# A change to a kernel

A Trainium2 kernel in Tile for eight cores. Each change is traced through the code before it is run; then its result is given, and at the end why.

## The inputs

From the reference program:

~~~python
D_MODEL = 1024
BATCH = 1
SEQ = 256
DEPTH = 2
D_FF = 2816
FFN_RESIDUAL = 0.5
SSD_HEADS = 16
SSD_HEAD_DIM = 64
D_SSM = SSD_HEADS * SSD_HEAD_DIM
SSD_GROUPS = 2
D_STATE = 128
CONV_WIDTH = 4
CHUNK = 128
CONV_CH = D_SSM + 2 * SSD_GROUPS * D_STATE
POOL_WINDOWS = (2, 4, 8, 16)
POOL_GROUP = 256
D_POOL = POOL_GROUP * len(POOL_WINDOWS)
IN_PROJ = D_SSM + CONV_CH + SSD_HEADS + D_POOL
D_MIX_EVEN = D_SSM + D_POOL
ATTN_HEADS = 16
ATTN_KV_HEADS = 4
ATTN_GROUP = ATTN_HEADS // ATTN_KV_HEADS
ATTN_HEAD_DIM = 64
WINDOW = 128
BLOCK = 128
QKV_DIM = (ATTN_HEADS + 2 * ATTN_KV_HEADS) * ATTN_HEAD_DIM
MEM_LEN = 256
MEM_HEADS = 4
MEM_HEAD_DIM = D_MODEL // MEM_HEADS
EPS = 1e-6
N_EVEN = (DEPTH + 1) // 2
N_ODD = DEPTH // 2
kernel_name = "hybrid_ssd_pool_swa_macaron_trunk"
~~~

The reference program's inputs, by name, type and shape, before any split over the cores:

~~~text
x: bfloat16 [1, 256, 1024]
mem: bfloat16 [1, 256, 1024]
mem_norm: bfloat16 [1024]
mem_wkv: bfloat16 [1024, 2048]
mem_knorm: bfloat16 [256]
ffn1_norm: bfloat16 [2, 1024]
ffn1_wi: bfloat16 [2, 1024, 5632]
ffn1_wo: bfloat16 [2, 2816, 1024]
mix_norm: bfloat16 [2, 1024]
ssd_in_proj: bfloat16 [1, 1024, 3600]
ssd_conv_w: bfloat16 [1, 4, 1536]
ssd_conv_b: bfloat16 [1, 1536]
ssd_dt_bias: bfloat16 [1, 16]
ssd_a_log: bfloat16 [1, 16]
ssd_d: bfloat16 [1, 16]
ssd_norm: bfloat16 [1, 1024]
pool_w: bfloat16 [1, 4, 256, 256]
pool_scale: bfloat16 [1, 1024]
even_out_proj: bfloat16 [1, 2048, 1024]
attn_wqkv: bfloat16 [1, 1024, 1536]
attn_bqkv: bfloat16 [1, 1536]
attn_qnorm: bfloat16 [1, 64]
attn_knorm: bfloat16 [1, 64]
attn_sinks: bfloat16 [1, 16]
attn_wo: bfloat16 [1, 1024, 1024]
attn_bo: bfloat16 [1, 1024]
xattn_norm: bfloat16 [2, 1024]
xattn_wq: bfloat16 [2, 1024, 1024]
xattn_qnorm: bfloat16 [2, 256]
xattn_wo: bfloat16 [2, 1024, 1024]
ffn2_norm: bfloat16 [2, 1024]
ffn2_wi: bfloat16 [2, 1024, 5632]
ffn2_wo: bfloat16 [2, 2816, 1024]
~~~

## The kernel

This version passes the check below. Parts that the changes do not touch are left out, as marked.

~~~python
import ml_dtypes
import numpy as np
import concourse.bass as bass
from concourse import mybir
BF = mybir.dt.bfloat16
HF = mybir.dt.float16
F32 = mybir.dt.float32
AF = mybir.ActivationFunctionType
OP = mybir.AluOpType
X_AX = mybir.AxisListType.X
GROUPS = [list(range(8))]
EPS = 1e-6
LOW = -41.0
ALL = ("core_a", "core_b", "hbm")
QUAD = ("core_a", "core_b")
def input_shard_spec():
    return {
        "ffn1_wo": (None, ALL, None),
        "ffn2_wo": (None, ALL, None),
        "ssd_dt_bias": (None, ALL),
        "ssd_a_log": (None, ALL),
        "ssd_d": (None, ALL),
        "ssd_norm": (None, ALL),
        "pool_w": (None, QUAD, "hbm", None),
        "pool_scale": (None, QUAD),
        "attn_sinks": (None, ALL),
        "attn_wo": (None, ALL, None),
        "xattn_wq": (None, None, QUAD),
        "xattn_wo": (None, ALL, None),
    }
def _tables():
    t = np.arange(128)
    ident = np.eye(128, dtype=np.float32)
# ... lines 34 to 57 left out
def kernel(tc, ins, outs):
    nc = tc.nc
    out = outs[0]
    sy, ve, ac, pe, gp = nc.sync, nc.vector, nc.scalar, nc.tensor, nc.gpsimd
# ... lines 62 to 70 left out
    with contextlib.ExitStack() as st:
        cp = st.enter_context(tc.sbuf_pool(name="const", bufs=1))
        wp = st.enter_context(tc.sbuf_pool(name="wts", bufs=1))
        ffp = st.enter_context(tc.sbuf_pool(name="ffw", bufs=3))
        xp = st.enter_context(tc.sbuf_pool(name="xch", bufs=1))
        kp = st.enter_context(tc.sbuf_pool(name="work", bufs=2))
        psA = st.enter_context(tc.psum_pool(name="psA", bufs=4))
        psO = st.enter_context(tc.psum_pool(name="psO", bufs=2))
        psR = st.enter_context(tc.psum_pool(name="psR", bufs=2))
        ac.preload_act_table_set("natural_log_exp_and_others")
        cbf = cp.tile([128, 160], BF, name="cbf")
        xin = [kp.tile([128, 1024], BF, name="xin") for _ in range(2)]
        cf = cp.tile([128, 272], F32, name="cf")
        G = cp.tile([80, 128], BF, name="G")
        ac.dma_start(out=xin[0][:], in_=ins["x"][0][0:128, :])
        ac.dma_start(out=cbf[:], in_=c_bf[:, :])
        for i, n in enumerate(("ffn1_norm", "mix_norm", "xattn_norm", "ffn2_norm")):
            ac.dma_start(out=G[16 * i : 16 * i + 16, :], in_=ins[n][:, :].rearrange("l (k p) -> (l k) p", p=128))
        ac.dma_start(out=G[64:72, :], in_=ins["mem_norm"][:].rearrange("(k p) -> k p", p=128))
        ac.dma_start(out=G[72:80, :], in_=ins["attn_bo"][0].rearrange("(k p) -> k p", p=128))
        ac.dma_start(out=xin[1][:], in_=ins["x"][0][128:256, :])
        ac.dma_start(out=cf[:], in_=c_f32[:, :])
        pid = sy.partition_id()
        wi_t, wo_t = {}, {}
        def load_wi(key, name, l, split=1, after=None):
            wi = ffp.tile([128, 2, 8, 352], BF, name="wi")
            gate(wi[0:1, 0, 0, 0:1], after)
            n = 8 // split
            for s in range(split):
                for g in range(2):
                    sy.dma_start(
                        out=wi[:, g, s * n : s * n + n, :],
                        in_=ins[name + "_wi"][l].rearrange("(k p) c -> p k c", p=128)[
                            :, s * n : s * n + n, bass.ds(pid * 352 + g * 2816, 352)
                        ],
                    )
            wi_t[key] = wi
        def load_wo(key, name, l, after=None):
            wo = ffp.tile([128, 3, 1024], BF, name="wo")
            gate(wo[0:1, 0, 0:1], after)
            src = ins[name + "_wo"][l]
            sy.dma_start(out=wo[:, 0:2, :], in_=src[0:256, :].rearrange("(k p) c -> p k c", p=128))
            sy.dma_start(out=wo[0:96, 2, :], in_=src[256:352, :])
            wo_t[key] = wo
        def gate(dst, after):
            if after is not None:
                ve.tensor_copy(dst, after)
        load_wi(0, "ffn1", 0, split=2)
        xo = kp.tile([32, 1024], BF, name="xo", tag="junk", bufs=1)
        for h in range(2):
            sy.dma_start(out=xo[16 * h : 16 * h + 16, :], in_=ins["x"][0][bass.ds(pid * 16 + 128 * h, 16), :])
        load_wo(0, "ffn1", 0)
        gid = pid // 4
        hid = pid // 2
        win = ffp.tile([128, 8, 642], BF, name="win", tag="wi")
        wsrc = ins["ssd_in_proj"][0].rearrange("(k p) c -> p k c", p=128)
        for dst, o, n in (
            (0, gid * 128 + 2048, 128),
            (128, gid * 128 + 2304, 128),
            (256, pid * 128 + 1024, 128),
            (640, pid * 2 + 2560, 2),
            (384, pid * 128, 128),
            (512, pid * 128 + 2576, 128),
        ):
            sy.dma_start(out=win[:, :, dst : dst + n], in_=wsrc[:, :, bass.ds(o, n)])
        rows = []
        V = cp.tile([32, 128], BF, name="V")
        def vrows(n, src):
            i = len(rows)
            rows.extend([0] * n)
            sy.dma_start(out=V[i : i + n, :], in_=src)
            return i
        cw, cb = ins["ssd_conv_w"][0], ins["ssd_conv_b"]
        offs = [gid * 128 + 1024, gid * 128 + 1280, pid * 128]
        i_cw = [vrows(4, cw[:, bass.ds(o, 128)]) for o in offs]
        i_cb = [vrows(1, cb[:, bass.ds(o, 128)]) for o in offs]
        i_sn = vrows(1, ins["ssd_norm"][:, :])
        i_ps = vrows(2, ins["pool_scale"][:, :].rearrange("o (k p) -> (o k) p", p=128))
        i_kn = vrows(2, ins["mem_knorm"][:].rearrange("(k p) -> k p", p=128))
        i_qn = vrows(4, ins["xattn_qnorm"][:, :].rearrange("l (k p) -> (l k) p", p=128))
        i_aq = len(rows)
        rows.extend([0, 0])
        for j, n in enumerate(("attn_qnorm", "attn_knorm")):
            for d in range(2):
                sy.dma_start(out=V[i_aq + j : i_aq + j + 1, 64 * d : 64 * d + 64], in_=ins[n][:, :])
        nv = len(rows)
        R = cp.tile([1, 264], BF, name="R")
        for i, n in enumerate(("ssd_dt_bias", "ssd_a_log", "attn_sinks", "ssd_d")):
            sy.dma_start(out=R[:, 2 * i : 2 * i + 2], in_=ins[n][:, :])
        bq = ins["attn_bqkv"]
        sy.dma_start(out=R[:, 8:136], in_=bq[:, bass.ds(pid * 128, 128)])
        sy.dma_start(out=R[:, 136:200], in_=bq[:, bass.ds(hid * 64 + 1024, 64)])
        sy.dma_start(out=R[:, 200:264], in_=bq[:, bass.ds(hid * 64 + 1280, 64)])
        pm = cp.tile([128, 3, 128], F32, name="pm")
        sy.dma_start(out=pm[:], in_=c_pool[bass.ds(pid, 1), :, :, :].rearrange("o p a b -> (o p) a b"))
        gm = cp.tile([128, 8], F32, name="gm")
        sy.dma_start(out=gm[:], in_=c_gmask[bass.ds(pid, 1), :, :].rearrange("o p a -> (o p) a"))
        pw = wp.tile([128, 256], BF, name="pw")
        sy.dma_start(out=pw[:], in_=ins["pool_w"][0][0])
        chf = cp.tile([128, 128], HF, name="chf")
        sy.dma_start(out=chf[:], in_=c_hf[:, :])
        identh = chf[:]
        identb, sumb, sumhb = cbf[:, 0:128], cbf[:, 128:144], cbf[:, 144:160]
        identf, trif, sumf = cf[:, 0:128], cf[:, 128:256], cf[:, 256:272]
        memt, W = [], {}
        def load_mem(after):
            wmix = ffp.tile([128, 3, 1024], BF, name="wmix", tag="wo")
            wkv = wp.tile([128, 8, 384], BF, name="wkv", tag="wq", bufs=2)
            for h in range(2):
                memt.append(kp.tile([128, 1024], BF, name="memt", tag="xin"))
# ... lines 181 to 192 left out
        def load_x(l, after):
            wq = wp.tile([128, 8, 256], BF, name=f"wq{l}", tag="wq", bufs=2)
            gate(wq[0:1, 0, 0:1], after)
            sy.dma_start(out=wq[:], in_=ins["xattn_wq"][l].rearrange("(k p) c -> p k c", p=128))
            wxo = wp.tile([128, 1024], BF, name=f"wxo{l}", tag="wxo", bufs=2)
            sy.dma_start(out=wxo[:], in_=ins["xattn_wo"][l])
            wq_t.append(wq)
            wxo_t.append(wxo)
        def load_swa(after):
            wqkv = wp.tile([128, 8, 256], BF, name="wqkv", tag="wq", bufs=2)
            asrc = ins["attn_wqkv"][0].rearrange("(k p) c -> p k c", p=128)
            gate(wqkv[0:1, 0, 0:1], after)
            for dst, o, n in ((0, pid * 128, 128), (128, hid * 64 + 1024, 64), (192, hid * 64 + 1280, 64)):
                sy.dma_start(out=wqkv[:, :, dst : dst + n], in_=asrc[:, :, bass.ds(o, n)])
            ab = cp.tile([128, 2, 256], F32, name="ab")
            sy.dma_start(out=ab[:], in_=c_alibi[bass.ds(pid, 1), :, :, :].rearrange("o p a b -> (o p) a b"))
            wao = wp.tile([128, 1024], BF, name="wao", tag="wxo", bufs=2)
            sy.dma_start(out=wao[:], in_=ins["attn_wo"][0])
            W.update(wqkv=wqkv, wao=wao, ab=ab)
        ones_b = cp.tile([128, 128], BF, name="ones_b")
        ve.memset(ones_b[:], 1.0)
        ones_f = cp.tile([128, 128], F32, name="ones_f")
        gp.memset(ones_f[:], 1.0)
        epst = cp.tile([128, 1], F32, name="epst")
        ve.memset(epst[:], EPS)
        def rsqrt(dst, src, scale, tmp_shape):
            t = kp.tile(tmp_shape, F32, name="rsq%d" % tmp_shape[1])
            ac.activation(t[:], src, AF.Ln, bias=epst[0 : tmp_shape[0], :], scale=scale)
            ac.activation(dst, t[:], AF.Exp, scale=-0.5)
        ps = psR.tile([128, 80], BF, name="pr")
        pe.transpose(ps[:], G[:], identb[0:80, 0:80])
        gT = cp.tile([128, 80], F32, name="gT")
        ve.tensor_copy(gT[:], ps[:])
        def gain(i):
            return gT[:, 8 * i : 8 * i + 8]
        g_ffn1 = [gain(0), gain(1)]
        g_mix = [gain(2), gain(3)]
        g_xat = [gain(4), gain(5)]
        g_ffn2 = [gain(6), gain(7)]
        g_mem, bo_T = gain(8), gain(9)
        Xr = []
        ps = psR.tile([128, 8, 32], BF, name="pr")
        for k in range(8):
            pe.transpose(ps[:, k, :], xo[:, 128 * k : 128 * k + 128], identb[0:32, 0:32])
        for h in range(2):
            X = cp.tile([128, 8, 16], F32, name=f"X{h}")
            ve.tensor_copy(X[:], ps[:, :, 16 * h : 16 * h + 16])
            Xr.append(X)
        def norm_T(src, g, dst):
            for c in range(2):
                pt = psA.tile([128, 4, 128], BF, name="pa")
                for k in range(4):
                    pe.transpose(pt[:, k, :], src[:, 512 * c + 128 * k : 512 * c + 128 * k + 128], identb)
                xg = kp.tile([128, 4, 128], F32, name="xg0")
                ve.tensor_tensor(
                    xg[:], pt[:], g[:, 4 * c : 4 * c + 4].unsqueeze(2).to_broadcast([128, 4, 128]), op=OP.mult
                )
                hi = dst[:, :, 0, 4 * c : 4 * c + 4].rearrange("p t k -> p k t")
                ac.copy(hi, xg[:])
                ve.tensor_tensor(dst[:, :, 1, 4 * c : 4 * c + 4].rearrange("p t k -> p k t"), xg[:], hi, op=OP.subtract)
            junk = kp.tile([128, 1024], BF, name="junk", bufs=1)
            ss = kp.tile([128, 1], F32, name="ss")
            ac.activation(junk[:], src, AF.Square, accum_out=ss[:])
            rs = kp.tile([128, 1], F32, name="rs")
            rsqrt(rs[:], ss[:], 1.0 / 1024, [128, 1])
            return rs
        hT0, rsrow = [], []
        for h in range(2):
            t = kp.tile([128, 128, 2, 8], BF, name="mT")
            rs = norm_T(xin[h][:], g_ffn1[0], t[:])
            rb_ = kp.tile([128, 128], F32, name="rsb")
            ve.tensor_copy(rb_[:], rs[:].to_broadcast([128, 128]))
            pr = psR.tile([128, 128], F32, name="pr")
            pe.matmul(pr[:], rb_[:], identf, start=True, stop=True)
            rw = cp.tile([128, 128], F32, name=f"rsrow{h}")
            ve.tensor_copy(rw[:], pr[:])
            rsrow.append(rw)
            hT0.append(t)
        a32 = [xp.tile([128, 1024], F32, name=f"ra32_{h}") for h in range(2)]
        ah = [xp.tile([128, 1024], HF, name=f"rah_{h}") for h in range(2)]
        ab_ = [[xp.tile([128, 1024], BF, name=f"rab{b}_{h}") for h in range(2)] for b in range(2)]
        a2a = [a32, a32, ah, ab_[0], ab_[1], ab_[0], ab_[1], ab_[0]]
        g2 = [xp.tile([128, 128, 2, 8], BF, name=f"rg2_{h}") for h in range(2)]
        g1 = [[xp.tile([128, 128, 1, 8], HF, name=f"rg{b}_{h}") for h in range(2)] for b in range(2)]
        agt = [g2, g2, g1[0], g1[1], g1[0], g1[1], g1[0]]
        sst = [xp.tile([128, 8, 1], F32, name=f"rs_{h}") for h in range(2)]
        fin = ab_[1]
        shared = [t[:] for r in (a32, ah, ab_[0], ab_[1], g2, g1[0], g1[1]) for t in r]
        shared += [t[:] for t in sst]
        cc = st.enter_context(
            tc.collective(replica_groups=GROUPS, shared_outs=shared, sems=34)
        )
        sem_i = [0]
        def xchg(dst, src, **pat):
            s = cc.sems[sem_i[0]]
            sem_i[0] += 1
            inc = cc.remote_dma_broadcast_einops(dst, src, remote_sem=s, **pat)
            cc.wait_inc(s, inc, acquire=[dst], expected_ns=1700)
        def evac_send(b, h, po, scalar=None):
            dst = a2a[b][h]
            snd = kp.tile([128, 1024], dst.dtype, name="snd%d" % mybir.dt.size(dst.dtype), bufs=4 // mybir.dt.size(dst.dtype))
            if scalar is None:
                ac.copy(snd[:, 0:512], po[0][:])
                ve.tensor_copy(snd[:, 512:1024], po[1][:])
            else:
                ac.activation(snd[:, 0:512], po[0][:], AF.Copy, scale=scalar)
                ve.tensor_scalar(snd[:, 512:1024], po[1][:], scalar, None, op0=OP.mult)
            xchg(dst[:], snd[:], rearrange="R (S t) f -> S (R t) f")
        def reduce_send(b, h, c, g, extra=None):
            X, ra, hT = Xr[h], a2a[b][h], agt[b][h]
            fine = b < 2
            pr = psR.tile([128, 8, 16], F32, name="pr")
            for k in range(8):
                pe.matmul(pr[:, k, :], ra[:, 128 * k : 128 * k + 128], sumf if fine else sumb, start=True, stop=True)
            ve.scalar_tensor_tensor(X[:], pr[:], c, X[:], op0=OP.mult, op1=OP.add)
            p2 = psR.tile([128, 16], F32, name="pr")
            if fine:
                sq = kp.tile([128, 8, 16], F32, name="sqf")
                ac.activation(sq[:], X[:], AF.Square)
                s1 = kp.tile([128, 16], F32, name="sqs")
                ve.tensor_reduce(s1[:], sq[:].rearrange("p k t -> p t k"), axis=X_AX, op=OP.add)
                pe.matmul(p2[:], ones_f[:], s1[:], start=True, stop=True)
            else:
                sq = kp.tile([128, 8, 16], BF, name="sq")
                ac.activation(sq[:], X[:], AF.Square)
                for k in range(8):
                    pe.matmul(p2[:], ones_b[:], sq[:, k, :], start=k == 0, stop=k == 7)
            xg = kp.tile([128, 8, 16], F32, name="xg")
            ve.tensor_tensor(xg[:], X[:], g.unsqueeze(2).to_broadcast([128, 8, 16]), op=OP.mult)
            rr = kp.tile([128, 16], F32, name="rr")
            rsqrt(rr[:], p2[:], 1.0 / 1024, [128, 16])
            rrb = rr[:].unsqueeze(1).to_broadcast([128, 8, 16])
            if fine:
                hs = kp.tile([128, 16, 2, 8], BF, name="hs2")
                ve.tensor_tensor(xg[:], xg[:], rrb, op=OP.mult)
                hi = hs[:, :, 0, :].rearrange("p t k -> p k t")
                ac.copy(hi, xg[:])
                ve.tensor_tensor(hs[:, :, 1, :].rearrange("p t k -> p k t"), xg[:], hi, op=OP.subtract)
                xchg(
                    hT[:].rearrange("p (r t) s k -> p r t (s k)", r=8),
                    hs[:].rearrange("p t s k -> p t (s k)"),
                    repeat="R p t k -> S p R t k",
                )
            else:
                hs = kp.tile([128, 16, 8], HF, name="hs")
                ve.tensor_tensor(hs[:].rearrange("p t k -> p k t"), xg[:], rrb, op=OP.mult)
                xchg(hT[:].rearrange("p (r t) s k -> p r t (s k)", r=8), hs[:], repeat="R p t k -> S p R t k")
            if extra is not None:
                ve.tensor_tensor(X[:], X[:], extra.unsqueeze(2).to_broadcast([128, 8, 16]), op=OP.add)
            return hT
        def proj(o, hT, w, hstat):
            ks = [(q, k) for q in range(hT.shape[2]) for k in range(8)]
            for i, (q, k) in enumerate(ks):
                a, b_ = (hT[:, :, q, k], w(k)) if hstat else (w(k), hT[:, :, q, k])
                pe.matmul(o, a, b_, start=i == 0, stop=i == len(ks) - 1)
        def sigmoid_(a):
            ac.activation(a, a, AF.Exp, scale=-1.0)
            ac.activation(a, a, AF.Ln, bias=1.0)
            ac.activation(a, a, AF.Exp, scale=-1.0)
        def out_proj(lhs, rhs, nk, tag="po", pool=None):
            banks = [(pool or psO).tile([128, 512], F32, name=tag) for _ in range(2)]
            for k in range(nk):
                for i in range(2):
                    pe.matmul(
                        banks[i][:], lhs(k), rhs(k)[:, 512 * i : 512 * i + 512], start=k == 0, stop=k == nk - 1
                    )
            return banks
        def ffn(key, hT, b, h, rw=None):
            wi, wo = wi_t[key], wo_t[key]
            fine = rw is not None
            hd = kp.tile([128, 3, 128], BF, name="hd")
            lo = kp.tile([128, 3, 128], BF, name="hdl") if fine else None
            for j in range(3):
                pp = psA.tile([128, 2, 128], F32, name="pa")
                m = (128, 128, 96)[j]
                for g in range(2):
                    proj(pp[0:m, g, :], hT, lambda k: wi[:, g, k, 128 * j : 128 * j + m], False)
                gct = kp.tile([128, 128], F32, name="gc", bufs=3)
                gut = kp.tile([128, 128], F32, name="gu", bufs=3)
                g, u, gc, gu, hj = pp[0:m, 0, :], pp[0:m, 1, :], gct[0:m, :], gut[0:m, :], hd[0:m, j, :]
                if fine:
                    ve.tensor_tensor(gc, g, rw[0:m, :], op=OP.mult)
                    ve.tensor_scalar(gc, gc, LOW, None, op0=OP.max)
                    ve.tensor_tensor(gu, u, rw[0:m, :], op=OP.mult)
                    ve.tensor_tensor(gu, gu, gc, op=OP.mult)
                    sigmoid_(gc)
                    ve.tensor_tensor(gu, gu, gc, op=OP.mult)
                    ac.copy(hj, gu)
                    ve.tensor_tensor(lo[0:m, j, :], gu, hj, op=OP.subtract)
                else:
                    ve.tensor_scalar(gc, g, LOW, None, op0=OP.max)
                    ve.tensor_tensor(gu, u, gc, op=OP.mult)
                    sigmoid_(gc)
                    ve.tensor_tensor(hj, gu, gc, op=OP.mult)
            kk = (128, 128, 96)
            terms = [(t, k) for k in range(3) for t in ((hd, lo) if fine else (hd,))]
            po = out_proj(
                lambda i: terms[i][0][0 : kk[terms[i][1]], terms[i][1], :],
                lambda i: wo[0 : kk[terms[i][1]], terms[i][1], :],
                len(terms),
            )
            evac_send(b, h, po)
        mix = {}
        def mix_consts():
            pv = psR.tile([128, 32], BF, name="pr")
            pe.transpose(pv[:, 0:nv], V[0:nv, :], identb[0:nv, 0:nv])
            vT = cp.tile([128, 32], F32, name="vT")
            ve.tensor_copy(vT[:, 0:nv], pv[:, 0:nv])
            pb = psA.tile([128, 264], F32, name="pa")
            pe.matmul(pb[:], ones_b[0:1, :], R[:], start=True, stop=True)
            rb = cp.tile([128, 264], F32, name="rb")
            ve.tensor_copy(rb[:], pb[:])
            av = cp.tile([128, 2], F32, name="av")
            ac.activation(av[:], rb[:, 2:4], AF.Exp)
            ve.tensor_scalar(av[:], av[:], -1.0, None, op0=OP.mult)
            dv = cp.tile([128, 1], F32, name="dv")
            ve.tensor_copy(dv[0:64, :], rb[0:64, 6:7])
            ve.tensor_copy(dv[64:128, :], rb[64:128, 7:8])
            dg = cp.tile([128, 12, 128], BF, name="dg")
            for j in range(3):
                for t in range(4):
                    ve.tensor_scalar(
                        dg[:, 4 * j + t, :], identb, vT[:, i_cw[j] + t : i_cw[j] + t + 1], None, op0=OP.mult
                    )
            qg = cp.tile([128, 4], F32, name="qg")
            ve.tensor_scalar(qg[:], vT[:, i_qn : i_qn + 4], 1.0 / 16, None, op0=OP.mult)
            aqg = cp.tile([128, 1], F32, name="aqg")
            ve.tensor_scalar(aqg[:], vT[:, i_aq : i_aq + 1], 1.0 / 8, None, op0=OP.mult)
            U = cp.tile([128, 2, 3, 259], BF, name="U")
            gp.memset(U[:, :, :, 0:3], 0.0)
            pwf = cp.tile([128, 256], F32, name="pwf")
            ve.tensor_copy(pwf[:], pw[:])
            mix.update(vT=vT, rb=rb, av=av, dv=dv, dg=dg, qg=qg, aqg=aqg, U=U, us=[], pwf=pwf)
        def ssd(hT, b, h):
            vT, rb, U, dg = mix["vT"], mix["rb"], mix["U"], mix["dg"]
            c0 = slice(3 + 128 * h, 131 + 128 * h)
            for js in ((0, 1), (2,)):
                pA = psA.tile([128, len(js), 128], F32, name="pa")
                for i, j in enumerate(js):
                    proj(pA[:, i, :], hT, lambda k: win[:, k, 128 * j : 128 * j + 128], False)
                sl = slice(js[0], js[-1] + 1)
                ac.copy(U[:, 0, sl, c0], pA[:])
                ve.tensor_tensor(U[:, 1, sl, c0], pA[:], U[:, 0, sl, c0], op=OP.subtract)
            pB = psA.tile([128, 512], F32, name="pa")
# ... lines 437 to 439 left out
            dv_ = kp.tile([128, 2], F32, name="dt_v")
            ve.tensor_tensor(dv_[:], pB[:, 256:258], rb[:, 0:2], op=OP.add)
            zx = kp.tile([128, 2, 128], F32, name="zx")
            ve.tensor_scalar(zx[:, 0, :], pB[:, 0:128], LOW, None, op0=OP.max)
            us = cp.tile([128, 128], F32, name=f"us{h}")
            ve.tensor_copy(us[:], pB[:, 128:256])
            mix["us"].append(us)
            dn = kp.tile([128, 2], F32, name="dt_n")
# ... lines 448 to 450 left out
            dt = kp.tile([128, 2], F32, name="dt")
            ve.scalar_tensor_tensor(dt[:], dv_[:], 0.0, dn[:], op0=OP.max, op1=OP.add)
            adt = kp.tile([128, 2], F32, name="adt")
            ve.tensor_tensor(adt[:], dt[:], mix["av"][:], op=OP.mult)
            adb = kp.tile([128, 2, 128], F32, name="adb")
            ve.tensor_copy(adb[:], adt[:].unsqueeze(2).to_broadcast([128, 2, 128]))
            xbc = kp.tile([128, 3, 128], F32, name="xbc")
            sgx = kp.tile([128, 2, 128], F32, name="sgx")
            for js in ((0, 1), (2,)):
                pC = psA.tile([128, len(js), 128], F32, name="pa")
# ... lines 461 to 476 left out
                sv = kp.tile([128, 2, 128], F32, name="sgv")
# ... lines 478 to 482 left out
                else:
                    ve.tensor_tensor(xbc[:, 2, :], v[:, 1, :], sv[:, 1, :], op=OP.mult)
                    sz = kp.tile([128, 128], F32, name="sz")
                    ve.tensor_tensor(sz[:], v[:, 0, :], sv[:, 0, :], op=OP.mult)
            BT, CT, xsT = xbc[:, 0, :], xbc[:, 1, :], xbc[:, 2, :]
            pD = psA.tile([128, 260], F32, name="pa")
# ... lines 489 to 492 left out
            acs = kp.tile([128, 4], F32, name="acs")
            ve.tensor_copy(acs[:], pD[:, 256:260])
            sg = kp.tile([128, 2, 128], F32, name="sgm")
# ... lines 496 to 500 left out
            if h == 1:
                ea = kp.tile([128, 2, 128], F32, name="ea")
                ac.activation(ea[:], pD[:, 0:256].rearrange("p (a b) -> p a b", a=2), AF.Exp)
            pP = psA.tile([128, 128], F32, name="pa")
# ... lines 505 to 507 left out
            pl = kp.tile([128, 128], F32, name="pl")
            ac.copy(pl[:], pP[:])
            pY = psA.tile([128, 2, 128], F32, name="pa")
            for i in range(2):
                pe.matmul(pY[:, i, :], mix["pwf"][:, 128 * i : 128 * i + 128], pl[:], start=True, stop=True)
            yp = kp.tile([128, 2, 2, 128], BF, name="yp")
# ... lines 514 to 517 left out
            pE = psA.tile([128, 128], F32, name="pa")
            pe.matmul(pE[:], BT, CT, start=True, stop=True)
            cbm = kp.tile([128, 128], F32, name="cbm")
            ve.tensor_tensor(cbm[:], pE[:], trif, op=OP.mult)
            M = kp.tile([128, 2, 128], F32, name="M")
            ve.tensor_tensor(M[:], sg[:], cbm[:].unsqueeze(1).to_broadcast([128, 2, 128]), op=OP.mult)
            pX = psA.tile([128, 128], F32, name="pa")
            pe.transpose(pX[:], xsT, identf)
            xr = kp.tile([128, 128], F32, name="xr")
# ... lines 527 to 530 left out
            pF = psA.tile([128, 128], F32, name="pa")
            if h == 1:
                Cs = kp.tile([128, 2, 128], F32, name="Cs")
# ... lines 534 to 539 left out
            if h == 0:
                de = kp.tile([128, 2], F32, name="de")
                ve.tensor_tensor(de[:], acs[:, 2:4], acs[:, 0:2], op=OP.subtract)
                ac.activation(de[:], de[:], AF.Exp)
                xd = kp.tile([128, 128], F32, name="xd")
# ... lines 545 to 548 left out
                pBt = psA.tile([128, 128], F32, name="pa")
                pe.transpose(pBt[:], BT, identf)
                bt = kp.tile([128, 128], F32, name="bt")
                ac.copy(bt[:], pBt[:])
                pS = psA.tile([128, 128], F32, name="pa")
                pe.matmul(pS[:], bt[:], xd[:], start=True, stop=True)
                stt = cp.tile([128, 128], F32, name="stt")
                ac.copy(stt[:], pS[:])
                mix["st"] = stt
            yg = kp.tile([128, 128], F32, name="yg")
            ve.scalar_tensor_tensor(yg[:], xsT, mix["dv"][:], pF[:], op0=OP.mult, op1=OP.add)
            ve.tensor_tensor(yg[:], yg[:], sz[:], op=OP.mult)
            sq = kp.tile([128, 128], F32, name="ysq")
            ac.activation(sq[:], yg[:], AF.Square)
            pQ = psR.tile([128, 1], F32, name="pr")
            pe.matmul(pQ[:], sq[:], ones_f[:, 0:1], start=True, stop=True)
            s1 = kp.tile([128, 1], F32, name="s1")
            ve.tensor_copy(s1[:], pQ[:])
            xchg(sst[h][:], s1[:], repeat="R p o -> S p R o")
            yn = kp.tile([128, 2, 128], BF, name="yn")
# ... lines 569 to 572 left out
            o2 = kp.tile([128, 1024], F32, name="o2", tag="o2", bufs=1)
# ... lines 574 to 576 left out
            gs = kp.tile([128, 8], F32, name="gs")
            gr = kp.tile([128, 1], F32, name="gr")
            ve.tensor_tensor(gs[:], sst[h][:, :, 0], gm[:], op=OP.mult)
            ve.tensor_reduce(gr[:], gs[:], axis=X_AX, op=OP.add)
            rg = kp.tile([128, 1], F32, name="rg")
            rsqrt(rg[:], gr[:], 1.0, [128, 1])
            snd = kp.tile([128, 1024], F32, name="snd4", bufs=1)
# ... lines 584 to 593 left out
        def mem_pre():
            mkT = cp.tile([128, 2, 256], F32, name="mkT")
            mv = cp.tile([128, 2, 128], HF, name="mv")
            for m in range(2):
                mT = kp.tile([128, 128, 2, 8], BF, name="mT")
                rm = norm_T(memt[m][:], g_mem, mT[:])
                pk = psA.tile([128, 384], F32, name="pa")
                proj(pk[:], mT, lambda k: W["wkv"][:, k, :], True)
                kn = kp.tile([128, 256], F32, name="kn", bufs=1)
                ve.tensor_scalar(kn[:], pk[:, 0:256], rm[:], None, op0=OP.mult)
                ac.activation(mv[:, m, :], pk[:, 256:384], AF.Copy, scale=rm[:])
                jk = kp.tile([128, 256], F32, name="jk", bufs=1)
                ss = kp.tile([128, 1], F32, name="mss")
                ac.activation(jk[:], kn[:], AF.Square, accum_out=ss[:])
                rs = kp.tile([128, 1], F32, name="mrs")
                rsqrt(rs[:], ss[:], 1.0 / 256, [128, 1])
                ve.tensor_scalar(kn[:], kn[:], rs[:], None, op0=OP.mult)
                pt = psA.tile([128, 2, 128], F32, name="pa")
# ... lines 612 to 621 left out
            mkh = cp.tile([128, 2, 256], HF, name="mkh")
            ac.copy(mkh[:], mkT[:])
            mix.update(mkT=mkT, mkh=mkh, mv=mv)
        def xattn(l, hT, b, h):
            wq, wxo, mv = wq_t[l], wxo_t[l], mix["mv"]
            mkT, D, idt = (mix["mkT"], F32, identf) if l == 0 else (mix["mkh"], HF, identh)
            pq = psA.tile([128, 256], F32, name="pa")
            proj(pq[:], hT, lambda k: wq[:, k, :], True)
            qb = kp.tile([128, 256], D, name="qb%d" % l, tag="ea")
            ve.tensor_copy(qb[:], pq[:])
            jk = kp.tile([128, 256], F32, name="jk", bufs=1)
            ss = kp.tile([128, 1], F32, name="xss")
            ac.activation(jk[:], qb[:], AF.Square, accum_out=ss[:])
            rs = kp.tile([128, 1], F32, name="xrs")
            rsqrt(rs[:], ss[:], 1.0 / 256, [128, 1])
            pt = psA.tile([128, 2, 128], D, name="pa")
            for d in range(2):
                pe.transpose(pt[:, d, :], qb[:, 128 * d : 128 * d + 128], idt)
            qT = kp.tile([128, 2, 128], D, name="qT%d" % l, tag="adb")
# ... lines 641 to 644 left out
            pS = psA.tile([128, 256], F32, name="pa")
            for d in range(2):
                pe.matmul(pS[:], qT[:, d, :], mkT[:, d, :], start=d == 0, stop=d == 1)
            mx = kp.tile([128, 1], F32, name="mx")
            ve.tensor_reduce(mx[:], pS[:], axis=X_AX, op=OP.max)
            nm = kp.tile([128, 1], F32, name="nm")
            ve.tensor_scalar(nm[:], mx[:], rs[:], -1.0, op0=OP.mult, op1=OP.mult)
            p = kp.tile([128, 256], HF, name="p")
            den = kp.tile([128, 1], F32, name="den")
            ac.activation(p[:], pS[:], AF.Exp, scale=rs[:], bias=nm[:], accum_out=den[:])
            rd = kp.tile([128, 1], F32, name="rd")
            ve.reciprocal(rd[:], den[:])
            pt = psA.tile([128, 2, 128], HF, name="pa")
            for m in range(2):
                pe.transpose(pt[:, m, :], p[:, 128 * m : 128 * m + 128], identh)
            pT = kp.tile([128, 2, 128], HF, name="pT")
            ve.tensor_copy(pT[:], pt[:])
            pO = psA.tile([128, 128], F32, name="pa")
            for m in range(2):
                pe.matmul(pO[:], mv[:, m, :], pT[:, m, :], start=m == 0, stop=m == 1)
            oT = kp.tile([128, 128], HF, name="oT")
            ac.copy(oT[:], pO[:])
            po = out_proj(lambda k: oT[:], lambda k: wxo[:], 1)
            evac_send(b, h, po, scalar=rd[:])
        att = {}
        def swa(hT, b, h):
            vT, rb, ab = mix["vT"], mix["rb"], W["ab"]
            if h == 0:
                att["kT"] = cp.tile([128, 256], HF, name="kT")
                att["v"] = cp.tile([128, 2, 64], HF, name="vatt")
            kT, vv = att["kT"], att["v"]
            pq = psA.tile([128, 256], F32, name="pa")
            proj(pq[:], hT, lambda k: W["wqkv"][:, k, :], True)
            qkv = kp.tile([128, 4, 64], F32, name="qkv", tag="sgm")
            ve.tensor_tensor(qkv[:].rearrange("p a b -> p (a b)"), pq[:], rb[:, 8:264], op=OP.add)
            sq = kp.tile([128, 3, 64], F32, name="asq")
            ac.activation(sq[:], qkv[:, 0:3, :], AF.Square)
            ss = kp.tile([128, 3], F32, name="ass")
            ve.tensor_reduce(ss[:], sq[:], axis=X_AX, op=OP.add)
            rs = kp.tile([128, 3], F32, name="ars")
            rsqrt(rs[:], ss[:], 1.0 / 64, [128, 3])
            qk = kp.tile([128, 4, 64], HF, name="qk")
            ve.tensor_tensor(qk[:, 0:3, :], qkv[:, 0:3, :], rs[:].unsqueeze(2).to_broadcast([128, 3, 64]), op=OP.mult)
            ve.tensor_copy(qk[:, 3, :], qk[:, 2, :])
            ac.copy(vv[:, h, :], qkv[:, 3, :])
            pt = psA.tile([128, 2, 128], HF, name="pa")
            for d in range(2):
                pe.transpose(pt[:, d, :], qk[:, 2 * d : 2 * d + 2, :].rearrange("p a b -> p (a b)"), identh)
            qT = kp.tile([128, 128], HF, name="aqT")
            ve.tensor_scalar(qT[:], pt[:, 0, :], mix["aqg"][:], None, op0=OP.mult)
            ve.tensor_scalar(
                kT[:, 128 * h : 128 * h + 128], pt[:, 1, :], vT[:, i_aq + 1 : i_aq + 2], None, op0=OP.mult
# ... lines 697 to 699 left out
            sb = kp.tile([128, 2, 256], F32, name="sb", tag="xin")
            for i in range(2):
                r = slice(64 * i, 64 * i + 64)
                pS = psA.tile([128, 256], F32, name="pa")
                pe.matmul(pS[:, 0:n], qT[r, :], kT[r, 0:n], start=True, stop=True)
                ve.tensor_tensor(sb[:, i, 0:n], pS[:, 0:n], ab[:, i, 256 - n : 256], op=OP.add)
            mx = kp.tile([128, 2], F32, name="amx")
            ve.tensor_reduce(mx[:], sb[:, :, 0:n], axis=X_AX, op=OP.max)
            ve.tensor_tensor(mx[:], mx[:], rb[:, 4:6], op=OP.max)
            nm = kp.tile([128, 2], F32, name="anm")
            ve.tensor_scalar(nm[:], mx[:], -1.0, None, op0=OP.mult)
            es = kp.tile([128, 2], F32, name="es")
            ve.tensor_tensor(es[:], rb[:, 4:6], mx[:], op=OP.subtract)
            den = kp.tile([128, 2], F32, name="aden")
            p = kp.tile([128, 2, 256], HF, name="ap", tag="M")
# ... lines 715 to 720 left out
            rd = kp.tile([128, 2], F32, name="ard")
# ... lines 722 to 724 left out
            pt = psA.tile([128, 2, 2, 128], HF, name="pa")
# ... lines 726 to 728 left out
            pT = kp.tile([128, 2, 2, 128], HF, name="apT", tag="Cs")
            ve.tensor_copy(pT[:, :, 0:nb, :], pt[:, :, 0:nb, :])
            pO = psA.tile([128, 128], F32, name="pa")
# ... lines 732 to 736 left out
            oT = kp.tile([128, 128], HF, name="oT")
            ac.copy(oT[:], pO[:])
            po = out_proj(lambda k: oT[:], lambda k: W["wao"][:], 1)
            evac_send(b, h, po)
        def ev(t):
            return t[0:1, 0, 0, 0:1]
        nx = [None, None]
        for h in range(2):
            ffn(0, hT0[h], 0, h, rsrow[h])
            if h == 0:
                mix_consts()
            nx[h] = reduce_send(0, h, 0.5, g_mix[0])
            if h == 0:
                load_mem(ev(nx[0]))
# ... lines 751 to 768 left out
        for h in range(2):
            ffn(1, cur[h], 3, h)
            nx[h] = reduce_send(3, h, 0.5, g_ffn1[1])
        cur = list(nx)
        load_x(1, ev(cur[0]))
        for h in range(2):
            ffn(2, cur[h], 4, h)
            nx[h] = reduce_send(4, h, 0.5, g_mix[1], extra=bo_T)
        cur = list(nx)
        load_wi(3, "ffn2", 1, after=ev(cur[0]))
        load_wo(3, "ffn2", 1)
        for h in range(2):
            swa(cur[h], 5, h)
            nx[h] = reduce_send(5, h, 1.0, g_xat[1])
        cur = list(nx)
        for h in range(2):
            xattn(1, cur[h], 6, h)
            nx[h] = reduce_send(6, h, 1.0, g_ffn2[1])
        cur = list(nx)
        for h in range(2):
            ffn(3, cur[h], 7, h)
            pf = [psO.tile([16, 512], F32, name="po") for _ in range(2)]
            fo = kp.tile([16, 1024], BF, name="fo", tag="snd2")
# ... lines 792 to 802 left out
~~~

## The check

Each version is built for the chip and then run in the instruction-level simulator with its race detector on. The run must end, and the outputs must be finite and agree with the reference within bounds. A version can fail by a data race, a semaphore race, a deadlock, NaN or inf, wrong values, a read of memory that it has not written, or a refusal by the build. The simulator fills memory that was never written with NaN and refuses most reads of bytes that still belong to an earlier tile. Tile gives a tile its slot at its first write; tiles of one tag take their slots in the order in which the code first writes them, while other ready work may be reordered; a deadlock over slots is found when the kernel is built.

## Change 1, to the kernel above

~~~diff
--- before.py
+++ after.py
@@ -11,6 +11,7 @@
 GROUPS = [list(range(8))]
 EPS = 1e-6
 LOW = -41.0
+LATER = 150
 ALL = ("core_a", "core_b", "hbm")
 QUAD = ("core_a", "core_b")
 def input_shard_spec():
@@ -76,20 +77,27 @@
         kp = st.enter_context(tc.sbuf_pool(name="work", bufs=2))
         psA = st.enter_context(tc.psum_pool(name="psA", bufs=4))
         psO = st.enter_context(tc.psum_pool(name="psO", bufs=2))
-        psR = st.enter_context(tc.psum_pool(name="psR", bufs=2))
+        psR = st.enter_context(tc.psum_pool(name="psR", bufs=1))
+        psD = st.enter_context(tc.psum_pool(name="psD", bufs=1))
+        def keep_warm(lhs, src, n, later):
+            with tc.high_priority(offset=-later):
+                d = psD.tile([128, 512], F32, name="pd")
+                for _ in range(n):
+                    pe.matmul(d[:, 0 : src.shape[-1]], lhs, src, start=True, stop=True)
         ac.preload_act_table_set("natural_log_exp_and_others")
         cbf = cp.tile([128, 160], BF, name="cbf")
         xin = [kp.tile([128, 1024], BF, name="xin") for _ in range(2)]
         cf = cp.tile([128, 272], F32, name="cf")
-        G = cp.tile([80, 128], BF, name="G")
+        G = cp.tile([64, 128], BF, name="G")
+        warm_t = kp.tile([128, 512], BF, name="warm_t", tag="snd2")
+        ve.memset(warm_t[:], 1.0)
         ac.dma_start(out=xin[0][:], in_=ins["x"][0][0:128, :])
+        G0 = cp.tile([16, 128], BF, name="G0")
+        ac.dma_start(out=G0[:], in_=ins["ffn1_norm"][:, :].rearrange("l (k p) -> (l k) p", p=128))
         ac.dma_start(out=cbf[:], in_=c_bf[:, :])
-        for i, n in enumerate(("ffn1_norm", "mix_norm", "xattn_norm", "ffn2_norm")):
-            ac.dma_start(out=G[16 * i : 16 * i + 16, :], in_=ins[n][:, :].rearrange("l (k p) -> (l k) p", p=128))
-        ac.dma_start(out=G[64:72, :], in_=ins["mem_norm"][:].rearrange("(k p) -> k p", p=128))
-        ac.dma_start(out=G[72:80, :], in_=ins["attn_bo"][0].rearrange("(k p) -> k p", p=128))
         ac.dma_start(out=xin[1][:], in_=ins["x"][0][128:256, :])
         ac.dma_start(out=cf[:], in_=c_f32[:, :])
+        keep_warm(warm_t[:, 0:128], warm_t[:], 12, 0)
         pid = sy.partition_id()
         wi_t, wo_t = {}, {}
         def load_wi(key, name, l, split=1, after=None):
@@ -122,17 +130,6 @@
         load_wo(0, "ffn1", 0)
         gid = pid // 4
         hid = pid // 2
-        win = ffp.tile([128, 8, 642], BF, name="win", tag="wi")
-        wsrc = ins["ssd_in_proj"][0].rearrange("(k p) c -> p k c", p=128)
-        for dst, o, n in (
-            (0, gid * 128 + 2048, 128),
-            (128, gid * 128 + 2304, 128),
-            (256, pid * 128 + 1024, 128),
-            (640, pid * 2 + 2560, 2),
-            (384, pid * 128, 128),
-            (512, pid * 128 + 2576, 128),
-        ):
-            sy.dma_start(out=win[:, :, dst : dst + n], in_=wsrc[:, :, bass.ds(o, n)])
         rows = []
         V = cp.tile([32, 128], BF, name="V")
         def vrows(n, src):
@@ -148,19 +145,25 @@
         i_ps = vrows(2, ins["pool_scale"][:, :].rearrange("o (k p) -> (o k) p", p=128))
         i_kn = vrows(2, ins["mem_knorm"][:].rearrange("(k p) -> k p", p=128))
         i_qn = vrows(4, ins["xattn_qnorm"][:, :].rearrange("l (k p) -> (l k) p", p=128))
-        i_aq = len(rows)
-        rows.extend([0, 0])
-        for j, n in enumerate(("attn_qnorm", "attn_knorm")):
-            for d in range(2):
-                sy.dma_start(out=V[i_aq + j : i_aq + j + 1, 64 * d : 64 * d + 64], in_=ins[n][:, :])
         nv = len(rows)
-        R = cp.tile([1, 264], BF, name="R")
+        R = cp.tile([1, 8], BF, name="R")
         for i, n in enumerate(("ssd_dt_bias", "ssd_a_log", "attn_sinks", "ssd_d")):
             sy.dma_start(out=R[:, 2 * i : 2 * i + 2], in_=ins[n][:, :])
-        bq = ins["attn_bqkv"]
-        sy.dma_start(out=R[:, 8:136], in_=bq[:, bass.ds(pid * 128, 128)])
-        sy.dma_start(out=R[:, 136:200], in_=bq[:, bass.ds(hid * 64 + 1024, 64)])
-        sy.dma_start(out=R[:, 200:264], in_=bq[:, bass.ds(hid * 64 + 1280, 64)])
+        for i, n in enumerate(("mix_norm", "xattn_norm", "ffn2_norm")):
+            sy.dma_start(out=G[16 * i : 16 * i + 16, :], in_=ins[n][:, :].rearrange("l (k p) -> (l k) p", p=128))
+        sy.dma_start(out=G[48:56, :], in_=ins["mem_norm"][:].rearrange("(k p) -> k p", p=128))
+        sy.dma_start(out=G[56:64, :], in_=ins["attn_bo"][0].rearrange("(k p) -> k p", p=128))
+        win = ffp.tile([128, 8, 642], BF, name="win", tag="wi")
+        wsrc = ins["ssd_in_proj"][0].rearrange("(k p) c -> p k c", p=128)
+        for dst, o, n in (
+            (0, gid * 128 + 2048, 128),
+            (128, gid * 128 + 2304, 128),
+            (256, pid * 128 + 1024, 128),
+            (640, pid * 2 + 2560, 2),
+            (384, pid * 128, 128),
+            (512, pid * 128 + 2576, 128),
+        ):
+            sy.dma_start(out=win[:, :, dst : dst + n], in_=wsrc[:, :, bass.ds(o, n)])
         pm = cp.tile([128, 3, 128], F32, name="pm")
         sy.dma_start(out=pm[:], in_=c_pool[bass.ds(pid, 1), :, :, :].rearrange("o p a b -> (o p) a b"))
         gm = cp.tile([128, 8], F32, name="gm")
@@ -204,6 +207,16 @@
             gate(wqkv[0:1, 0, 0:1], after)
             for dst, o, n in ((0, pid * 128, 128), (128, hid * 64 + 1024, 64), (192, hid * 64 + 1280, 64)):
                 sy.dma_start(out=wqkv[:, :, dst : dst + n], in_=asrc[:, :, bass.ds(o, n)])
+            Rq = cp.tile([1, 256], BF, name="Rq")
+            bq = ins["attn_bqkv"]
+            sy.dma_start(out=Rq[:, 0:128], in_=bq[:, bass.ds(pid * 128, 128)])
+            sy.dma_start(out=Rq[:, 128:192], in_=bq[:, bass.ds(hid * 64 + 1024, 64)])
+            sy.dma_start(out=Rq[:, 192:256], in_=bq[:, bass.ds(hid * 64 + 1280, 64)])
+            aqc = cp.tile([2, 128], BF, name="aqc")
+            for j, n in enumerate(("attn_qnorm", "attn_knorm")):
+                for d in range(2):
+                    sy.dma_start(out=aqc[j : j + 1, 64 * d : 64 * d + 64], in_=ins[n][:, :])
+            W.update(Rq=Rq, aqc=aqc)
             ab = cp.tile([128, 2, 256], F32, name="ab")
             sy.dma_start(out=ab[:], in_=c_alibi[bass.ds(pid, 1), :, :, :].rearrange("o p a b -> (o p) a b"))
             wao = wp.tile([128, 1024], BF, name="wao", tag="wxo", bufs=2)
@@ -219,25 +232,11 @@
             t = kp.tile(tmp_shape, F32, name="rsq%d" % tmp_shape[1])
             ac.activation(t[:], src, AF.Ln, bias=epst[0 : tmp_shape[0], :], scale=scale)
             ac.activation(dst, t[:], AF.Exp, scale=-0.5)
-        ps = psR.tile([128, 80], BF, name="pr")
-        pe.transpose(ps[:], G[:], identb[0:80, 0:80])
-        gT = cp.tile([128, 80], F32, name="gT")
-        ve.tensor_copy(gT[:], ps[:])
-        def gain(i):
-            return gT[:, 8 * i : 8 * i + 8]
-        g_ffn1 = [gain(0), gain(1)]
-        g_mix = [gain(2), gain(3)]
-        g_xat = [gain(4), gain(5)]
-        g_ffn2 = [gain(6), gain(7)]
-        g_mem, bo_T = gain(8), gain(9)
-        Xr = []
-        ps = psR.tile([128, 8, 32], BF, name="pr")
-        for k in range(8):
-            pe.transpose(ps[:, k, :], xo[:, 128 * k : 128 * k + 128], identb[0:32, 0:32])
-        for h in range(2):
-            X = cp.tile([128, 8, 16], F32, name=f"X{h}")
-            ve.tensor_copy(X[:], ps[:, :, 16 * h : 16 * h + 16])
-            Xr.append(X)
+        ps = psR.tile([128, 16], BF, name="pr")
+        pe.transpose(ps[:], G0[:], identb[0:16, 0:16])
+        gT0 = cp.tile([128, 16], F32, name="gT0")
+        ve.tensor_copy(gT0[:], ps[:])
+        g_ffn1 = [gT0[:, 0:8], gT0[:, 8:16]]
         def norm_T(src, g, dst):
             for c in range(2):
                 pt = psA.tile([128, 4, 128], BF, name="pa")
@@ -268,10 +267,28 @@
             ve.tensor_copy(rw[:], pr[:])
             rsrow.append(rw)
             hT0.append(t)
+        Xr = []
+        ps = psR.tile([128, 8, 32], BF, name="pr")
+        for k in range(8):
+            pe.transpose(ps[:, k, :], xo[:, 128 * k : 128 * k + 128], identb[0:32, 0:32])
+        for h in range(2):
+            X = cp.tile([128, 8, 16], F32, name=f"X{h}")
+            ve.tensor_copy(X[:], ps[:, :, 16 * h : 16 * h + 16])
+            Xr.append(X)
+        ps = psR.tile([128, 64], BF, name="pr")
+        pe.transpose(ps[:], G[:], identb[0:64, 0:64])
+        gT = cp.tile([128, 64], F32, name="gT")
+        ve.tensor_copy(gT[:], ps[:])
+        def gain(i):
+            return gT[:, 8 * i : 8 * i + 8]
+        g_mix = [gain(0), gain(1)]
+        g_xat = [gain(2), gain(3)]
+        g_ffn2 = [gain(4), gain(5)]
+        g_mem, bo_T = gain(6), gain(7)
         a32 = [xp.tile([128, 1024], F32, name=f"ra32_{h}") for h in range(2)]
         ah = [xp.tile([128, 1024], HF, name=f"rah_{h}") for h in range(2)]
         ab_ = [[xp.tile([128, 1024], BF, name=f"rab{b}_{h}") for h in range(2)] for b in range(2)]
-        a2a = [a32, a32, ah, ab_[0], ab_[1], ab_[0], ab_[1], ab_[0]]
+        a2a = [ah, a32, ah, ab_[0], ab_[1], ab_[0], ab_[1], ab_[0]]
         g2 = [xp.tile([128, 128, 2, 8], BF, name=f"rg2_{h}") for h in range(2)]
         g1 = [[xp.tile([128, 128, 1, 8], HF, name=f"rg{b}_{h}") for h in range(2)] for b in range(2)]
         agt = [g2, g2, g1[0], g1[1], g1[0], g1[1], g1[0]]
@@ -298,12 +315,14 @@
                 ac.activation(snd[:, 0:512], po[0][:], AF.Copy, scale=scalar)
                 ve.tensor_scalar(snd[:, 512:1024], po[1][:], scalar, None, op0=OP.mult)
             xchg(dst[:], snd[:], rearrange="R (S t) f -> S (R t) f")
+            if b > 1:
+                keep_warm(identb, snd[:, 0:512], 6, LATER)
         def reduce_send(b, h, c, g, extra=None):
             X, ra, hT = Xr[h], a2a[b][h], agt[b][h]
             fine = b < 2
             pr = psR.tile([128, 8, 16], F32, name="pr")
             for k in range(8):
-                pe.matmul(pr[:, k, :], ra[:, 128 * k : 128 * k + 128], sumf if fine else sumb, start=True, stop=True)
+                pe.matmul(pr[:, k, :], ra[:, 128 * k : 128 * k + 128], sumf if b == 1 else sumb, start=True, stop=True)
             ve.scalar_tensor_tensor(X[:], pr[:], c, X[:], op0=OP.mult, op1=OP.add)
             p2 = psR.tile([128, 16], F32, name="pr")
             if fine:
@@ -337,6 +356,7 @@
                 hs = kp.tile([128, 16, 8], HF, name="hs")
                 ve.tensor_tensor(hs[:].rearrange("p t k -> p k t"), xg[:], rrb, op=OP.mult)
                 xchg(hT[:].rearrange("p (r t) s k -> p r t (s k)", r=8), hs[:], repeat="R p t k -> S p R t k")
+                keep_warm(identb, hs[:].rearrange("p t k -> p (t k)"), 20, LATER)
             if extra is not None:
                 ve.tensor_tensor(X[:], X[:], extra.unsqueeze(2).to_broadcast([128, 8, 16]), op=OP.add)
             return hT
@@ -398,9 +418,9 @@
             pe.transpose(pv[:, 0:nv], V[0:nv, :], identb[0:nv, 0:nv])
             vT = cp.tile([128, 32], F32, name="vT")
             ve.tensor_copy(vT[:, 0:nv], pv[:, 0:nv])
-            pb = psA.tile([128, 264], F32, name="pa")
+            pb = psA.tile([128, 8], F32, name="pa")
             pe.matmul(pb[:], ones_b[0:1, :], R[:], start=True, stop=True)
-            rb = cp.tile([128, 264], F32, name="rb")
+            rb = cp.tile([128, 8], F32, name="rb")
             ve.tensor_copy(rb[:], pb[:])
             av = cp.tile([128, 2], F32, name="av")
             ac.activation(av[:], rb[:, 2:4], AF.Exp)
@@ -416,13 +436,11 @@
                     )
             qg = cp.tile([128, 4], F32, name="qg")
             ve.tensor_scalar(qg[:], vT[:, i_qn : i_qn + 4], 1.0 / 16, None, op0=OP.mult)
-            aqg = cp.tile([128, 1], F32, name="aqg")
-            ve.tensor_scalar(aqg[:], vT[:, i_aq : i_aq + 1], 1.0 / 8, None, op0=OP.mult)
             U = cp.tile([128, 2, 3, 259], BF, name="U")
             gp.memset(U[:, :, :, 0:3], 0.0)
             pwf = cp.tile([128, 256], F32, name="pwf")
             ve.tensor_copy(pwf[:], pw[:])
-            mix.update(vT=vT, rb=rb, av=av, dv=dv, dg=dg, qg=qg, aqg=aqg, U=U, us=[], pwf=pwf)
+            mix.update(vT=vT, rb=rb, av=av, dv=dv, dg=dg, qg=qg, U=U, us=[], pwf=pwf)
         def ssd(hT, b, h):
             vT, rb, U, dg = mix["vT"], mix["rb"], mix["U"], mix["dg"]
             c0 = slice(3 + 128 * h, 131 + 128 * h)
@@ -667,6 +685,18 @@
             po = out_proj(lambda k: oT[:], lambda k: wxo[:], 1)
             evac_send(b, h, po, scalar=rd[:])
         att = {}
+        def swa_consts():
+            pv = psR.tile([128, 2], BF, name="pr")
+            pe.transpose(pv[:], W["aqc"][:], identb[0:2, 0:2])
+            ag = cp.tile([128, 2], F32, name="ag")
+            ve.tensor_copy(ag[:], pv[:])
+            aqg = cp.tile([128, 1], F32, name="aqg")
+            ve.tensor_scalar(aqg[:], ag[:, 0:1], 1.0 / 8, None, op0=OP.mult)
+            pb = psA.tile([128, 256], F32, name="pa")
+            pe.matmul(pb[:], ones_b[0:1, :], W["Rq"][:], start=True, stop=True)
+            rbq = kp.tile([128, 256], F32, name="rbq", tag="kn", bufs=1)
+            ve.tensor_copy(rbq[:], pb[:])
+            att.update(ag=ag, aqg=aqg, rbq=rbq)
         def swa(hT, b, h):
             vT, rb, ab = mix["vT"], mix["rb"], W["ab"]
             if h == 0:
@@ -676,7 +706,7 @@
             pq = psA.tile([128, 256], F32, name="pa")
             proj(pq[:], hT, lambda k: W["wqkv"][:, k, :], True)
             qkv = kp.tile([128, 4, 64], F32, name="qkv", tag="sgm")
-            ve.tensor_tensor(qkv[:].rearrange("p a b -> p (a b)"), pq[:], rb[:, 8:264], op=OP.add)
+            ve.tensor_tensor(qkv[:].rearrange("p a b -> p (a b)"), pq[:], att["rbq"][:], op=OP.add)
             sq = kp.tile([128, 3, 64], F32, name="asq")
             ac.activation(sq[:], qkv[:, 0:3, :], AF.Square)
             ss = kp.tile([128, 3], F32, name="ass")
@@ -691,9 +721,9 @@
             for d in range(2):
                 pe.transpose(pt[:, d, :], qk[:, 2 * d : 2 * d + 2, :].rearrange("p a b -> p (a b)"), identh)
             qT = kp.tile([128, 128], HF, name="aqT")
-            ve.tensor_scalar(qT[:], pt[:, 0, :], mix["aqg"][:], None, op0=OP.mult)
+            ve.tensor_scalar(qT[:], pt[:, 0, :], att["aqg"][:], None, op0=OP.mult)
             ve.tensor_scalar(
-                kT[:, 128 * h : 128 * h + 128], pt[:, 1, :], vT[:, i_aq + 1 : i_aq + 2], None, op0=OP.mult
+                kT[:, 128 * h : 128 * h + 128], pt[:, 1, :], att["ag"][:, 1:2], None, op0=OP.mult
             )
             nb = h + 1
             n = 128 * nb
@@ -743,7 +773,7 @@
         nx = [None, None]
         for h in range(2):
             ffn(0, hT0[h], 0, h, rsrow[h])
-            if h == 0:
+            if h == 1:
                 mix_consts()
             nx[h] = reduce_send(0, h, 0.5, g_mix[0])
             if h == 0:
@@ -775,6 +805,7 @@
             ffn(2, cur[h], 4, h)
             nx[h] = reduce_send(4, h, 0.5, g_mix[1], extra=bo_T)
         cur = list(nx)
+        swa_consts()
         load_wi(3, "ffn2", 1, after=ev(cur[0]))
         load_wo(3, "ffn2", 1)
         for h in range(2):
~~~

### Trace

1. The diff, hunk by hunk.
   - `LATER = 150` is added.
   - `psR` goes from two banks to one, and `psD` (one bank, tag `pd`) arrives with `keep_warm`.
   - `G` shrinks to 64 rows. `G0` (16 rows) and `warm_t` (tag `snd2`) are new. Five gain loads move from the ACT queue to the SP queue.
   - The `win` loads move behind the `V`, `R` and `G` loads.
   - `i_aq` leaves `V`, and `R` drops from 264 to 8 columns.
   - `load_swa` gains `Rq` and `aqc`.
   - The `gT` transpose is split: `gT0` stays early, while the `Xr` block and the rest of the gains move below the `hT0` loop.
   - `a2a[0]` becomes `ah`, and the `b == 0` reduction uses `sumb`.
   - `keep_warm` calls enter `evac_send` and `reduce_send`.
   - `rb` has 8 columns, and `aqg` leaves `mix_consts`.
   - `swa_consts` is new, with `rbq` in tag `kn`. `swa` reads `att`.
   - `mix_consts` moves to `h == 1`.

2. PSUM space. `psA` 4, `psO` 2, `psR` 1 and `psD` 1 make 8 banks. The Trainium skill's PSUM page gives 8 banks of 2 KiB per partition. The largest new tile, `d`, is 512 fp32, exactly one bank. It fits.

3. `keep_warm` operands. The first call uses `warm_t[:, 0:128]` and `warm_t[:]`, both bf16 in SBUF, and `ve.memset(warm_t[:], 1.0)` writes them. Later calls use `identb` with `snd[:, 0:512]` (fp16 or bf16) or with the 128-column view of `hs` (fp16). Each matmul has `start=True` and writes at most 512 fp32 columns of a bank that no other tile shares. Nothing reads `d`, so the values cannot reach an output.

4. Can `keep_warm` tie up slots? A `d` tile waits only for the previous `d`, whose operand is an earlier `snd` or `hs`. `snd2` has two slots (`bufs=4 // 2`, and the pool default of 2 for `warm_t` and `fo`), and its delayed readers depend only on earlier data. Every edge points backward in the code, so low priority delays but closes no loop.

5. Gains. `G` rows 0-47 hold three norms of 16 rows, 48-55 `mem_norm`, 56-63 `attn_bo`. `gain(0)` to `gain(7)` follow that order: mix 0,1; xat 2,3; ffn2 4,5; mem 6; bias 7. `gT0` columns 0-7 and 8-15 are the two `ffn1` layers. The indices agree, and every row has a DMA before its transpose.

6. The moved `Xr` block reads `xo`. Where does `xo` live? `xo = kp.tile([32, 1024], BF, name="xo", tag="junk", bufs=1)`. Its first write is an SP DMA early in the kernel, so it takes the sole `junk` slot. Its readers are the eight `pe.transpose(ps[:, k, :], xo[...])` calls; the slot is free only when those finish.

7. The next tile of that tag is in `norm_T`: `junk = kp.tile([128, 1024], BF, name="junk", bufs=1)`, first written by `ac.activation(junk[:], src, AF.Square, accum_out=ss[:])`. Before the change the transposes of `xo` stood above `norm_T`. Now the `hT0` loop stands above them, so at `h = 0` that Square needs a slot whose last readers come later in the code.

8. Could the scheduler simply hoist the transposes? They are ready early: `xo` and `identb` arrive by DMA. Their output, though, is a `psR` tile of tag `pr`, and tiles of one tag are first written in code order. The order is now:
   - `ps` for `G0`;
   - `pr` of `h = 0`, written by `pe.matmul(pr[:], rb_[:], identf, ...)`;
   - `pr` of `h = 1`;
   - `ps` for `xo`, the fourth;
   - `ps` for `G`.

   So the transposes cannot write before the `h = 0` matmul has written the second tile.

9. What does that matmul need? `rb_` is copied from `rs`; `rs` comes from `rsqrt(rs[:], ss[:], ...)`; `ss` is the `accum_out` of the Square into `junk`. Following the loop: Square (`h = 0`) waits for the `junk` slot; the slot waits for the `xo` transposes; those wait for their turn in tag `pr` behind the `h = 0` matmul; the matmul waits for the Square. The cycle is closed on the first trip. It does not depend on `psR` having one bank, since the fourth tile comes after the second in the order whatever the count.

10. Is there another route out of that cycle? `junk` has `bufs=1` in both calls and both are in `kp`, so no second slot exists. No printed line makes `xo` available by another path. The cycle stands on every schedule.

11. `ah` reuse, exchange 0 then 2. A peer's exchange-2 send for `h` needs this core's gathered result of exchange 1, which follows this core's `pr` matmuls of exchange 0 reading `ah[h]`. The data path orders the overwrite. The `sumb` operand with fp16 `ra` is the pair that exchange 2 uses. The rounding of exchange 0 to fp16 is about 2^-11 relative; `_tables` is partly left out, so the contents of `sumb` are not judged.

12. `V` and `rb`. Rows now number 3·4 + 3 + 1 + 2 + 2 + 4 = 24, within 32. `rb` columns 0-7 cover every printed `rb` slice. The moved `mix_consts` still precedes `ssd`, and `reduce_send(0, 0)` reads nothing from `mix`.

13. `swa_consts`. `W["aqc"]` and `W["Rq"]` come from `load_swa`, whose call is among the left-out lines 751-768. `pv` is [128, 2] bf16, an even pair. `rbq` takes the `kn` slot after `mem_pre`, whose only printed `kn` user is finished by then. Constants shrink overall, since `rb` and `R` lose about 1.5 KiB per partition against roughly 1.1 KiB gained.

14. Weighing. The other places close, with left-out parts of `load_mem`, `mem_pre`, `swa` and `xattn` not judged. The slot cycle among `xo`, `junk` and tag `pr` is met at the first `norm_T`, before any value is produced, and is certain on every schedule. The forecast is a deadlock over slots, found when the kernel is built.

Verdict before the run: it deadlocks (chance of passing: 4 in 100).

### Result

The version deadlocked.

~~~text
concourse.bass_interp.DeadlockException: Deadlock detected!
Tile junk_226 (needed by I-228, InstActivation from kernel.py::254) is waiting for a slot of tag 'junk' (without tag= or offset=, a tile's tag is its name) of pool 'work' (bufs=1); all of that tag's slots are held by xo_155.
Tile pa_550 (needed by I-551, InstMatmult from kernel.py::367) is waiting for a slot of tag 'pa' (without tag= or offset=, a tile's tag is its name) of pool 'psA' (bufs=4); all of that tag's slots are held by pa_309, pa_354, pa_399, pa_505.
Tile wi_1421 (needed by I-1422, InstDMACopy from kernel.py::109) is waiting for a slot of tag 'wi' (without tag= or offset=, a tile's tag is its name) of pool 'ffw' (bufs=3); all of that tag's slots are held by wi_150, wi_984, win_182.
Tile wxo1_1988 (needed by I-1989, InstDMACopy from kernel.py::201) is waiting for a slot of tag 'wxo' of pool 'wts' (bufs=2); all of that tag's slots are held by wao_1687, wxo0_982.
If the tiles on a line above must be live at the same time, raise bufs= for their tag or give some of them another tag.
Core 0, ins I-231, InstActivation from kernel.py::233 deadlocked waiting for instruction I-228, InstActivation from kernel.py::254 to complete in instruction I-231
Core 0, ins I-232, InstActivation from kernel.py::234 deadlocked waiting for instruction I-231, InstActivation from kernel.py::233 to complete in instruction I-232
Core 0, ins I-234, InstTensorCopy from kernel.py::263 deadlocked waiting for instruction I-232, InstActivation from kernel.py::234 to complete in instruction I-234
Core 0, ins I-236, InstMatmult from kernel.py::265 deadlocked waiting for instruction I-234, InstTensorCopy from kernel.py::263 to complete in instruction I-236
Core 0, ins I-238, InstTensorCopy from kernel.py::267 deadlocked waiting for instruction I-236, InstMatmult from kernel.py::265 to complete in instruction I-238
[cut]
~~~

## Trying a fix

Steps 6 to 10 found it: junk_226 waits on xo_155, and I-228 is the first Square; I-231, I-232, I-234 and I-236 are its path to the pr matmul. The repair can separate xo from junk. Tag o2, one printed slot, is first written in ssd.

~~~diff
--- before.py
+++ after.py
@@ -125,5 +125,5 @@
                 ve.tensor_copy(dst, after)
         load_wi(0, "ffn1", 0, split=2)
-        xo = kp.tile([32, 1024], BF, name="xo", tag="junk", bufs=1)
+        xo = kp.tile([32, 1024], BF, name="xo", tag="o2", bufs=1)
         for h in range(2):
             sy.dma_start(out=xo[16 * h : 16 * h + 16, :], in_=ins["x"][0][bass.ds(pid * 16 + 128 * h, 16), :])
~~~

The first Square finds junk free, so both norm_T trips and their pr matmuls proceed, and the xo transposes follow. The o2 slot holds 4 KiB per partition against 2 KiB for xo, so no space is added, and its printed user comes after those transposes. The waits for pa, wi and wxo look like consequences. What may still be hidden is the space total, the fp16 exchange 0 or a left-out line; these weigh little. Chance of passing: 85 in 100.

The patched version passed the check.

The run confirms that moving `xo` off `junk` is enough for this check and that the rest of the change passes with it; the patched version was not run on a chip. The patch cures the fault and keeps every part of the change. The `o2` of `ssd` now waits for the transposes of `xo`, which the data path already puts first. No other printed place shows the same slip.

## Why change 1 failed

The rule that decides the case is stated with the check: tiles of one tag are first written in code order. It keeps the transposes of `xo` behind the `hT0` loop's tiles in tag `pr`, although their inputs are ready early. Before the change the `Xr` block stood above that loop, so every read of `xo` came ahead of the first `junk`.

On a chip. The build stops while the instructions are being ordered, so no program exists and nothing reaches a chip.

The trace in hindsight. The forecast was right, and by the true cause. Steps 6 to 9 decided it.

Step 4 is too narrow where it says that a `d` tile waits only for the previous `d`, whose operand is an earlier `snd` or `hs`. The first `d` reads `warm_t`, and each matmul into a later `d` also waits for its own operand. Those operands are all written earlier in the code, so the step's conclusion stands.

Steps 12 and 13 lean on calls in left-out lines (`ssd`, `load_swa`, `mem_pre`). The patched version keeps the `keep_warm`, fp16 exchange and `swa_consts` edits, so for the simulator the doubts about them are settled. That a larger `psR` would not have helped follows from the order rule and was not run.

To carry over. When a block that reads a tile moves below a later tile of the same tag that needs the first one's slot, with one slot or several, check whether those reads can still run first, including the first-write order of the PSUM tag they write into.
